# A change to a kernel

A Trainium2 kernel in Tile. Each change is traced through the code before it is run; then its result is given, and at the end why.

## The inputs

From the reference program:

~~~python
D_MODEL = 1024
BATCH = 1
SEQ = 256
DEPTH = 2
CHUNK = 64
Q_BLOCK = 128
ROPE_THETA = 500000.0
HEAD_DIM = 64
MLA_HEADS = 8
DIFF_HEADS = 4
FOX_HEADS = 4
D_MIX = (MLA_HEADS + DIFF_HEADS + FOX_HEADS) * HEAD_DIM
MLA_Q_RANK = 384
MLA_KV_RANK = 256
MLA_NOPE = 64
MLA_ROPE = 32
MLA_V = HEAD_DIM
DIFF_QK = HEAD_DIM // 2
DIFF_V = HEAD_DIM
DIFF_ROT = DIFF_QK // 4
DIFF_W = DIFF_HEADS * HEAD_DIM
FOX_W = FOX_HEADS * HEAD_DIM
IN_SPLITS = (MLA_Q_RANK, MLA_KV_RANK, MLA_ROPE,
             DIFF_W, DIFF_W, DIFF_W,
             FOX_W, FOX_W, FOX_W, FOX_HEADS)
IN_COLS = MLA_Q_RANK + MLA_KV_RANK + MLA_ROPE + 3 * DIFF_W + 3 * FOX_W + FOX_HEADS
N_EXPERTS = 16
N_GROUPS = 4
GROUP_SIZE = N_EXPERTS // N_GROUPS
TOP_K = 2
D_EXPERT = 512
DEEPNORM_ALPHA = (2 * DEPTH) ** 0.25
DEEPNORM_BETA = (8 * DEPTH) ** -0.25
LN_EPS = 1e-5
RMS_EPS = 1e-6
NEG_INF = -1e30
F32 = jnp.float32
D_FF = 2816
FFN_RESIDUAL = 0.5
SSD_HEADS = 16
SSD_HEAD_DIM = 64
SSD_GROUPS = 2
WINDOW = 128
def setup_inputs(seed=0):
    out = dict(first_inputs(seed))
    for name, value in second_inputs(seed + 1).items():
        if name != "x":
            out[name + "_2"] = value
    return out
def setup_inputs(seed=0):
    import zlib
    import numpy as np
    out = dict(_drawn_inputs(seed))
    spreads = {}
    factors = {'mla_q_norm_g': 8.0,
     'mla_kv_norm_g': 3.213,
     'diff_lam_k1': 3.323,
     'diff_subln_g': 2.715,
     'mem_norm_2': 7.332,
     'mem_knorm_2': 8.0,
     'ssd_conv_b_2': 3.858,
     'attn_bqkv_2': 4.569,
     'attn_qnorm_2': 7.84,
     'attn_knorm_2': 8.0,
     'attn_sinks_2': 18.825,
     'attn_bo_2': 4.142,
     'xattn_norm_2': 8.0,
     'xattn_qnorm_2': 8.0}
    for name, (base, spread) in spreads.items():
        noise = np.random.default_rng([zlib.crc32(name.encode()), seed]).standard_normal(out[name].shape)
        drawn = base * np.exp(spread * noise) if base else spread * noise
        out[name] = jnp.asarray(drawn.astype(out[name].dtype))
    for name, factor in factors.items():
        out[name] = (out[name] * factor).astype(out[name].dtype)
    return out
~~~

## The kernel

This version passes the check below. Parts that the changes do not touch are left out, as marked.

~~~python
import math
from contextlib import ExitStack
import numpy as np
import concourse.bass as bass
import concourse.tile as tile
from concourse import mybir
from concourse._compat import with_exitstack
F32 = mybir.dt.float32
F32R = mybir.dt.float32r
I32 = mybir.dt.int32
AF = mybir.ActivationFunctionType
OP = mybir.AluOpType
AX = mybir.AxisListType
P = 128
D = 1024
NEG = -1e30
ALPHA = 4.0 ** 0.25
# ... lines 18 to 24 stand in the diff
CAP = 64
def const_blob():
# ... lines 27 to 29 left out
    parts["ident"] = np.eye(P, dtype=f)
# ... lines 31 to 36 left out
    parts["slot"] = np.broadcast_to(i.astype(f)[None, :] - FAR, (P, P))
    freqs = []
    for rot in (32, 8):
        e = -np.arange(0, rot, 2, dtype=np.float32) / np.float32(rot)
        freqs.append(np.power(500000.0, e.astype(np.float64)).astype(f))
# ... lines 42 to 65 left out
                out[:, k, 2 * P:] = b[:, P:]
    return out.reshape(P, 12 * P)
# ... lines 68 to 88 stand in the diff
        return len(x) < n or x[-n]["left"] == 0
    def _tile(self, ring, x):
        self.rings[ring].append(x)
        name = ("stage", "piece")[ring]
        return self.pools[ring].tile([P, 2048], F32, name=name, tag=name)
# ... lines 94 to 102 stand in the diff
        nc = self.nc
        while self.split < len(self.pieces):
            self._load()
            p = self.pieces[self.split]
            u = self.units[p["u"]]
            if self.split >= upto and (self.limit is not None and self.split >= self.limit
                                       or not p.get("raw") and not self._room(1) or u["tile"] is None):
                break
            assert u["tile"] is not None, p
            if p.get("raw"):
                p["w"] = u["tile"]
                self.split += 1
                continue
            assert self._room(1), p
            a0, a1, b0, b1 = p["r"]
            src = u["tile"][:, a0:a1, b0:b1]
            n = (a1 - a0) * (b1 - b0)
# ... lines 120 to 134 left out
    def take(self, key):
        p = next(p for p in self.pieces if p["key"] == key and not p.get("taken"))
        p["taken"] = True
        self.out.append(p)
        self._split(p["n"] + 1)
        return p["w"]
    def release(self, n=1):
        for p in self.out[:n]:
            (self.units[p["u"]] if p.get("raw") else p)["left"] = 0
        del self.out[:n]
        self._split()
class LayerNorm:
    def __init__(self, k, res, name, gb, tags=None, g=None, plain=False, full=False):
        self.k, self.res, self.gb, self.tags, self.plain, self.full = k, res, gb, tags, plain, full
        n, l = name
        self.g, self.b = (g, None) if full else (k.gcol[n + "_g", l], k.gcol[n + "_b", l])
    def tile(self, t):
        k = self.k
        if self.full:
            if t == 0:
# ... lines 155 to 160 stand in the diff
            if t == 0:
                self.n = k.slot(self.tags[0]).rearrange("p (j n) -> p j n", j=8)
            self.copied = k.plain_t(self.res[:, t, :], t, self.n)
            if t == 0:
                self.hh = k.slot("m5", F32R).rearrange("p (t j f) -> p t j f", t=2, j=8)
                self.hl = k.slot("m2", F32R).rearrange("p (t j f) -> p t j f", t=2, j=8)
            v = self.res[:, t, :].rearrange("p (f j) -> p j f", j=8)
            self.parts = k.split(v, self.hh[:, t], self.hl[:, t])
        else:
            if t == 0:
                self.hi, self.lo = k.xt(self.tags[0]), k.xt(self.tags[1])
            self.copied = k.x_t(self.res[:, t, :], t, self.hi, self.lo, self.g, self.b)
# ... lines 173 to 175 left out
class RmsNorm:
    def __init__(self, k, src, name, tags):
        self.k, self.src, self.tags = k, src, tags
        self.g = k.gcol[name]
    def tile(self, t):
        k = self.k
        if t == 0:
            self.hi, self.lo = k.xt(self.tags[0]), k.xt(self.tags[1])
        k.x_t(self.src[:, t, :], t, self.hi, self.lo, self.g)
# ... lines 185 to 192 left out
        k.rsqrt(r, ss, 1, scale=1.0 / D)
# ... lines 194 to 199 left out
            nc.vector.tensor_scalar(diag, c["ident"], r[:, t:t + 1], None, op0=OP.mult)
# ... lines 201 to 203 left out
class Kern:
    def __init__(self, ctx, tc, I, out, consts_ap, coff, bands_ap, stop=None):
        self.tc, self.nc, self.I, self.out, self.stop = tc, tc.nc, I, out, stop
        pool = lambda name, bufs, **k: ctx.enter_context(tc.tile_pool(name=name, bufs=bufs, **k))
        self.cp = pool("consts", 1)
        self.sp = pool("stage", NSTAGE)
        self.wp = pool("piece", NPIECE)
        self.mp = pool("main", 1)
        self.small = pool("small", 2)
        self.ps = pool("psum", 1, space=bass.MemoryType.PSUM)
        self.dp = pool("dram", 1, space=bass.MemoryType.DRAM)
        self.bands_ap = bands_ap
        nc = self.nc
        nct = sum(n for _, n in coff.values())
        blob = self.cp.tile([P, nct - P], F32, name="blob")
        ident = self.cp.tile([P, P], F32, name="ident")
        self.load_ident = lambda: nc.sync.dma_start(ident, consts_ap[:, 0:P])
        self.load_consts = lambda: nc.sync.dma_start(blob, consts_ap[:, P:])
        self.c = {k: blob[:, o - P:o - P + n] for k, (o, n) in coff.items() if k != "ident"}
        self.c["ident"] = ident
        self.cp.tile([P, 8], F32, name="room")
        self.eps = self.cp.tile([P, 2], F32, name="eps")
# ... lines 226 to 232 stand in the diff
    def acc(self, pair=None):
        if pair is None:
            pair = self.n_acc // 2 % 2
            self.n_acc += 1
        return self.bank("acc" + "ab"[pair], 2)
    def mm(self):
        return self.bank("mm", 3)
    def tp(self):
        return self.bank("tp", 1)
    def m(self, i, dt=F32):
        return self.mp.tile([P, 2080 if i == 2 else 2048], dt, name=f"m{i}", tag=f"m{i}")
    def slot(self, tag, dt=F32):
        if tag[0] == "m":
            return self.m(int(tag[1:]), dt)[:, 0:2048]
# ... lines 247 to 252 stand in the diff
        I, ws = self.I, self.ws
        for l in range(2):
            def w_in(blocks):
                for b0, b1 in blocks:
                    self.plan_block("w_in", I["w_in"][l].rearrange("(p j) n -> p j n", j=8)[:, :, b0:b1], b1 - b0)
            w_in(WIN_BLOCKS[l:3])
            w = I["mla_w_uq"][l].rearrange("(c p) n -> p c n", p=P)
            for c0, c1 in ((0, 2), (2, 3)):
                u = ws.unit(w[:, c0:c1], c1 - c0, 768)
                for c in range(c1 - c0):
                    ws.piece("uq", u, c, c + 1, 0, 768)
            u = ws.unit(I["mla_w_ukv"][l].rearrange("(c p) n -> p c n", p=P), 2, 1024)
# ... lines 265 to 288 stand in the diff
            else:
                self.plan_block("fgn", I["ffn1_wi_2"][0].rearrange("(p j) n -> p j n", j=8)[:, :, 0:512], 512)
# ... lines 291 to 293 left out
        I, ws = self.I, self.ws
# ... lines 295 to 322 left out
        for j0 in range(0, 8, 4):
# ... lines 324 to 332 left out
        I, ws = self.I, self.ws
# ... lines 334 to 359 left out
        ws = self.ws
        for c0 in range(0, nchunk, 2):
# ... lines 362 to 371 left out
    def split(self, src, hi, lo):
# ... lines 373 to 375 left out
        return (self.nc.scalar.activation(hi, src, AF.Copy, scale=g),
                self.nc.vector.scalar_tensor_tensor(lo, src, g, hi.bitcast(F32), op0=OP.mult, op1=OP.subtract))
    def after(self, *ops):
        order = ExitStack()
        for x in ops:
            order.enter_context(self.tc.issue_after(x.ins))
        return order
    def table(self, func):
        self.nc.scalar.activation(self.sm(1, "warm"), self.eps[:, 0:1], func)
    def rsqrt(self, out, in_, eps_col, scale=1.0):
# ... lines 386 to 389 left out
        nc.scalar.activation(t, in_, AF.Sqrt, bias=self.eps[:, eps_col:eps_col + 1], scale=scale)
        nc.vector.tensor_scalar(v, in_, scale, (LN_EPS, RMS_EPS)[eps_col], op0=OP.mult, op1=OP.add)
# ... lines 392 to 396 left out
    def rsqrt1(self, out, in_, eps_col):
# ... lines 398 to 401 left out
        sqrt = nc.scalar.activation(t, in_, AF.Sqrt, bias=self.eps[:, eps_col:eps_col + 1])
# ... lines 403 to 408 left out
    def x_t(self, src, t, hi, lo, g=None, b=None):
        nc = self.nc
        ts = slice(t * P, (t + 1) * P)
# ... lines 412 to 418 stand in the diff
                if b is None:
                    last = self.split_gain(o, g[:, j:j + 1], hi[:, j, ts], lo[:, j, ts])
                elif k % 2:
                    nc.vector.tensor_scalar(o, o, g[:, j:j + 1], b[:, j:j + 1], op0=OP.mult, op1=OP.add)
                else:
                    nc.scalar.activation(o, o, AF.Identity, scale=g[:, j:j + 1], bias=b[:, j:j + 1])
            if g is None or b is not None:
                last = self.split(p.rearrange("p (a b) -> p a b", a=4), hi[:, 4 * q:4 * q + 4, ts], lo[:, 4 * q:4 * q + 4, ts])
        return last
    def plain_t(self, src, t, out):
        nc = self.nc
        for q in range(2):
            p = self.mm()
            for k in range(4):
                nc.tensor.transpose(p[:, k * P:(k + 1) * P], src[:, 4 * q + k:D:8], self.c["ident"])
# ... lines 434 to 464 left out
    def ln_gain(self, res, t, gb):
# ... lines 466 to 474 stand in the diff
        out = [self.gv() for _ in range(2)]
        for k in range(2):
            nc.gpsimd.partition_broadcast(out[k], row[0:1, k, :])
        yield out
    def gain_columns(self, part):
        nc, I = self.nc, self.I
# ... lines 481 to 483 left out
        cols = self.cp.tile([P, sum(n for _, n in names), 8], F32, name=f"gcol{part}")
        k = 0
        for name, n in names:
            ap = I[name]
            (nc.gpsimd if part == 2 else nc.sync).dma_start(cols[:, k:k + n, :], bass.AP(tensor=ap.tensor, offset=ap.offset, ap=[[8, P], [D, n], [1, 8]]))
# ... lines 489 to 495 left out
    def gv(self):
        return self.mp.tile([P, D], F32, name="gv", tag="gv", bufs=2)
    def load_row(self, v, n, offset=0, eng=None):
# ... lines 499 to 524 left out
    def vectors(self, part):
        nc, I = self.nc, self.I
# ... lines 527 to 534 left out
        rows = rows_t[:n_all, 0:P]
# ... lines 536 to 554 left out
        nc.tensor.transpose(p[:, 0:r], rows, self.c["ident"][:r, :r])
# ... lines 556 to 560 left out
            nc.tensor.transpose(p[:, P:P + 8], dx, self.c["ident"][:8, :8])
# ... lines 562 to 618 left out
        nc, I = self.nc, self.I
        res = self.mp.tile([P, 2, D], F32, name="res", tag="res")
# ... lines 621 to 659 left out
    def mixer(self, l, norm, res, steps=None, moe=None):
        nc, I, c, ws = self.nc, self.I, self.c, self.ws
# ... lines 662 to 669 left out
        m2 = self.m(2)
# ... lines 671 to 722 left out
        at = block(0)
# ... lines 724 to 727 left out
        at = block(1)
# ... lines 729 to 742 left out
        for c0 in range(0, 5, 2):
# ... lines 744 to 767 left out
        for t in range(2):
            acc = [self.acc(1 - t), self.acc(1 - t)]
            ts = slice(t * P, (t + 1) * P)
            for k in range(3):
                wh, wl = w[k]
                for nb in range(2):
                    ns = slice(nb * 384, (nb + 1) * 384)
# ... lines 775 to 781 left out
        for t in range(2):
            acc = [self.acc(1 - t), self.acc(1 - t)]
            ts = slice(t * P, (t + 1) * P)
            for k in range(2):
                wh, wl = w[k]
                for nb in range(2):
                    ns = slice(nb * 512, (nb + 1) * 512)
# ... lines 789 to 802 left out
                        nc.tensor.transpose(p[:98, h * P:(h + 1) * P], src[:, t, 4 * g + h, :], c["ident"])
# ... lines 804 to 811 left out
                pr = self.mp.tile([P, 2, 384], F32, name="prob", tag="prob", bufs=2)
# ... lines 813 to 825 left out
        at = block(4)
        if l == 0:
            late(at, moe)
        qkdT = self.m(3)[:, :2048].rearrange("p (k b n) -> p k b n", k=2, b=4)
        for k in range(2):
            for t in range(2):
                p = self.mm()
                for b in range(4):
                    nc.tensor.transpose(p[:, b * P:(b + 1) * P],
                                        qkd[:, k, t, 2 * b:2 * b + 2, :].rearrange("p h d -> p (h d)"), c["ident"])
                nc.scalar.activation(qkdT[:, k, :, t * P:(t + 1) * P], p.rearrange("p (b n) -> p b n", b=4), AF.Copy)
        attend([dict(kind="diff", i=i, q=[qkdT[64 * k:64 * k + 64, 0, i, :] for k in range(2)],
# ... lines 838 to 841 left out
        for k in range(2):
            for t in range(2):
                p = self.mm()
# ... lines 845 to 850 stand in the diff
                     v=[[fv[:, t, 2 * i + k, :] for t in range(2)] for k in range(2)], blk=6 + i) for i in range(2)])
        ln = LayerNorm(self, res, ("ln1", l), None, ("xh",), plain=True)
        def done(t, acc):
            for nb in range(2):
                v = res[:, t, nb * 512:(nb + 1) * 512]
                nc.vector.scalar_tensor_tensor(v, v, ALPHA, acc[t][nb], op0=OP.mult, op1=OP.add)
# ... lines 857 to 866 left out
        nc, I = self.nc, self.I
# ... lines 868 to 896 left out
    def att_scores(self, jb):
        nc = self.nc
        b0, b1 = self.acc(0), self.acc(0)
# ... lines 900 to 908 left out
    def att_softmax(self, jb, neg_lam, pr):
# ... lines 910 to 913 left out
        src = jb["s"]
        part = lambda t, k: pr[:, k, 0:P] if t == 0 else pr[:, k, P:384]
        if jb["kind"] == "fox":
# ... lines 917 to 921 left out
            src = [[part(t, k) for k in range(2)] for t in range(2)]
# ... lines 923 to 951 left out
        pr = jb["p"]
# ... lines 953 to 956 left out
                nc.tensor.transpose(p[:, (0, 1, 2)[b] * P:(b + 1) * P], pr[:, k, b * P:(b + 1) * P], c["ident"])
# ... lines 958 to 982 left out
        self.rsqrt(ss, ss, 1, scale=1.0 / 64)
# ... lines 984 to 994 left out
        nc, I = self.nc, self.I
# ... lines 996 to 1009 left out
    def moe(self, l, res, ln):
        nc, I, c, ws = self.nc, self.I, self.c, self.ws
        n, hh, hl = ln.n, ln.hh, ln.hl
        x = self.slot("m1")
        rows = [x[:, 0:D], x[:, D:2 * D]]
# ... lines 1015 to 1070 left out
        at_pp = nc.tensor.matmul(pp[:, 32:48], c["ones"], sel[:, 16:32], start=False, stop=True)
        posx = self.sm(32, "gposx")
        nc.vector.scalar_tensor_tensor(posx, sel, -FAR, pp[:, 0:32], op0=OP.mult, op1=OP.add)
        pm = [self.mp.tile([P, D], F32R, name="gv", tag="gv", bufs=2) for t in range(2)]
# ... lines 1075 to 1081 left out
        pos = self.sm(48, "gpos")
        nc.vector.tensor_copy(pos, pp[:, 0:48])
        gates = self.sm(32, "ggate")
        gsum = self.sm(2, "ggsum")
        gr = self.sm(2, "ggr")
        nc.vector.tensor_tensor(gates, sel, sc, op=OP.mult)
        nc.vector.tensor_reduce(gsum, gates.rearrange("p (t e) -> p t e", t=2), axis=AX.X, op=OP.add)
        nc.vector.reciprocal(gr, gsum)
        nc.vector.tensor_tensor(gates.rearrange("p (t e) -> p t e", t=2), gates.rearrange("p (t e) -> p t e", t=2),
# ... lines 1091 to 1093 left out
        nc.vector.tensor_reduce(ov, pos[:, 32:48], axis=AX.X, op=OP.max)
        nc.vector.tensor_scalar(ov, ov, CAP + 0.5, None, op0=OP.is_gt)
        nc.vector.tensor_copy(ovi, ov)
# ... lines 1097 to 1103 stand in the diff
                for k in range(2):
                    o = p[:, 256 * k:256 * k + 256]
                    j = j0 + k
                    for t in range(2):
                        m = pm[t][:, 256 * g:256 * g + 256]
                        nc.tensor.matmul(o, hh[:, t, j, :], m, start=(t == 0), stop=False)
                        nc.tensor.matmul(o, hl[:, t, j, :], m, start=False, stop=(t == 1))
                nc.scalar.activation(x[:, j0, :], p[:, 0:256], AF.Identity, scale=g1[:, j0:j0 + 1], bias=b1[:, j0:j0 + 1])
                at = nc.vector.tensor_scalar(x[:, j0 + 1, :], p[:, 256:512], g1[:, j0 + 1:j0 + 2], b1[:, j0 + 1:j0 + 2],
                                             op0=OP.mult, op1=OP.add)
            return at
# ... lines 1115 to 1121 stand in the diff
            for t in range(2):
                nc.tensor.matmul(p[:, 2 * pr:2 * pr + 2], pm[t][:, P * pr:P * pr + P].bitcast(F32),
                                 gates[:, 16 * t + 2 * pr:16 * t + 2 * pr + 2], start=(t == 0), stop=(t == 1))
# ... lines 1125 to 1132 stand in the diff
            for h in range(2):
                w = [ws.take(kind) for _ in range(2)]
                for jj in range(4):
                    j = 4 * h + jj
                    for k in range(2):
                        s = CAP * (2 * (pr % 2) + k)
                        mm = nc.tensor.matmul(o[64 * k:64 * k + 64, :], x[:, j, s:s + CAP], w[k][:, jj, :],
                                              start=(j == 0), stop=(j == 7))
                    if kind == "gate" and j == 0:
                        state["gate"] = mm
# ... lines 1143 to 1149 stand in the diff
        def tr(pr, a):
# ... lines 1151 to 1157 stand in the diff
            y = [self.acc(), self.acc()]
            for h in range(2):
                w = [ws.take("down") for _ in range(2)]
                for cc in range(2):
                    f = 2 * h + cc
                    for nb in range(2):
                        for k in range(2):
# ... lines 1165 to 1171 stand in the diff
            return yt
        def scatter(pr, yt):
            for t in range(2):
                for nb in range(2):
# ... lines 1176 to 1182 stand in the diff
        nxt = None
# ... lines 1184 to 1193 stand in the diff
                with self.after(*([state["gate"]] if pr < 8 else [])):
                    at = tr(pr - 1, pend)
                if pr == 8:
                    with self.after(state["silu"], state["tr"]):
                        ws.go(4)
# ... lines 1199 to 1214 stand in the diff
                ua = gate_or_up("up", pr)
            if pend is not None:
                y = down(pr - 1, at)
            if pr < 8:
                pend = act(pr, ga, ua)
# ... lines 1220 to 1228 stand in the diff
                with self.after(at_act, at_pm):
                    self.gain_columns(2)
# ... lines 1231 to 1266 stand in the diff
                p = self.tp()
                for k in range(4):
                    nc.tensor.transpose(p[:, k * P:(k + 1) * P], a[:, k * P:(k + 1) * P], c["ident"])
                nc.vector.tensor_copy(at, p.rearrange("p (k n) -> p k n", k=4))
                y = [self.mm(), self.mm()]
                for k in range(4):
                    nc.gpsimd.dma_start(w, I["exp_w_down"][l, e].rearrange("(c p) n -> p c n", p=P)[:, k])
                    for nb in range(2):
# ... lines 1275 to 1281 stand in the diff
        n.factor()
        for i in range(2):
            mix = RmsNorm(self, res, ("mix_norm_2", i), ("m0", "m3"))
# ... lines 1285 to 1287 left out
            xn = RmsNorm(self, res, ("xattn_norm_2", i), ("m1", "m2"))
# ... lines 1289 to 1293 left out
            f2 = RmsNorm(self, res, ("ffn2_norm_2", i), ("m0", "m3"))
# ... lines 1295 to 1297 left out
            n = None if i else RmsNorm(self, res, ("ffn1_norm_2", 1), ("xh", "xl"))
# ... lines 1299 to 1301 left out
    def gemm_rows(self, key, nchunk, lhs, first=True, last=True, acc=None, done=None, cuts=(4,)):
        ws = self.ws
# ... lines 1304 to 1306 left out
        for k0, k1 in zip(cuts, cuts[1:]):
            w = [ws.take(key) for _ in range(k0, k1)]
            for t in range(2):
                ts = slice(t * P, (t + 1) * P)
                for k in range(k0, k1):
                    wh, wl = w[k - k0]
                    ah, al = lhs(k)
                    for nb in range(2):
                        ns = slice(nb * 512, (nb + 1) * 512)
# ... lines 1316 to 1324 left out
    def gemm_halves(self, key, lhs, done):
        ws = self.ws
        nb0, nb1 = [[self.acc(k), self.acc(k)] for k in (1, 0)]
        acc = [[nb0[t], nb1[t]] for t in range(2)]
        w = [ws.take(key) for _ in range(4)]
        for nb in range(2):
            ns = slice(nb * 512, (nb + 1) * 512)
# ... lines 1332 to 1340 left out
        for t in range(2):
            ts = slice(t * P, (t + 1) * P)
            for k in range(4):
                wh, wl = w[k]
                ah, al = lhs(4 + k)
                for nb in range(2):
                    ns = slice(nb * 512, (nb + 1) * 512)
# ... lines 1348 to 1351 left out
    def gemm_block(self, key, hi, lo, pair=None, acc=None, done=None):
# ... lines 1353 to 1373 left out
    def add_res(self, res, t, acc, scale=None):
        for nb in range(2):
# ... lines 1376 to 1378 left out
    def ffn(self, res, name, n, nxt, mid=None):
        nc, ws = self.nc, self.ws
# ... lines 1381 to 1384 left out
        m2 = m2x.rearrange("p (b k n) -> p b k n", b=4, k=2)
        m1 = self.m(1, F32R)[:, :2048].rearrange("p (b k n) -> p b k n", b=4, k=2)
        pairs = (0, 1)
        def second(f, t, w, nbs=(0, 1)):
# ... lines 1389 to 1391 left out
            for nb in nbs:
                ns = slice(nb * 512, (nb + 1) * 512)
                at = self.mm3(acc[t][nb], (ah[:, ts], al[:, ts]), (wh[:, 0, ns], wl[:, 0, ns]), f == 0, f == NF - 1)
            return at
        g0, g1 = [[self.acc(k), self.acc(k)] for k in pairs]
        gate = self.gemm_block("fgn", hi, lo, acc=[g0[0], g1[0]])
        up = [g0[1], g1[1]]
        sa = [[m2x[:, 1024 * t + 512 * k:1024 * t + 512 * k + 512] for k in range(2)] for t in range(2)]
        at = []
# ... lines 1401 to 1412 left out
                nc.tensor.transpose(p[:, k * P:(k + 1) * P], a[:, k * P:(k + 1) * P], self.c["ident"])
            ts = slice(t * P, (t + 1) * P)
            self.split(p.rearrange("p (k n) -> p k n", k=4), m1[:, :, 0, ts], m1[:, :, 1, ts])
        acc = [[self.acc(k), self.acc(k)] for k in pairs]
        for f in range(4, NF):
# ... lines 1418 to 1420 left out
            gu = self.mm()
# ... lines 1422 to 1432 left out
            at = (at_pe, *self.split(a, m1[:, f % 4, 0], m1[:, f % 4, 1]))
        w = [ws.take("fo") for _ in range(4)]
        for t in range(2):
            for nbs in ((0, 1),) if nxt else ((0,), (1,)):
# ... lines 1437 to 1440 left out
                for nb in nbs:
                    ns = slice(nb * 512, (nb + 1) * 512)
# ... lines 1443 to 1446 left out
            if nxt:
                nxt.tile(t)
        if nxt:
            nxt.factor()
    def memory(self):
        nc, I = self.nc, self.I
        n = RmsNorm(self, self.mem, ("mem_norm_2", 0), None)
        x = self.m(1)[:, :2048].rearrange("p (j n) -> p j n", j=8)
        for t in range(2):
            for q in range(2):
                p = self.mm()
                for k in range(4):
                    nc.tensor.transpose(p[:, k * P:(k + 1) * P], self.mem[:, t, 4 * q + k:D:8], self.c["ident"])
                for k in range(4):
# ... lines 1461 to 1464 left out
                    else:
                        nc.scalar.activation(o, i, AF.Copy, scale=g)
        n.factor()
        self.mem_r = self.cp.tile([P, 2], F32, name="mem_r")
        nc.vector.tensor_copy(self.mem_r, n.r)
        self.memT = self.dp.tile([P, 2048], F32, name="memT")
        nc.gpsimd.dma_start(self.memT, x.rearrange("p j n -> p (j n)"))
        self.memKV = [self.dp.tile([P, 2048], F32, name=f"memKV{k}") for k in range(2)]
        self.memK = self.dp.tile([P, 2048], F32, name="memK")
# ... lines 1474 to 1498 stand in the diff
        nc.gpsimd.dma_start(m5, self.memKV[0])
        kn = m5.rearrange("p (t h d) -> p t h d", t=2, h=4)
        junk = self.gv()
# ... lines 1502 to 1505 left out
        self.rsqrt(ss.rearrange("p t h -> p (t h)"), ss.rearrange("p t h -> p (t h)"), 1, scale=1.0 / 256)
# ... lines 1507 to 1522 left out
    def xattn(self, res, i, n, nxt):
        nc, I, c = self.nc, self.I, self.c
# ... lines 1525 to 1533 left out
        pt, sc, at = {}, {}, {}
# ... lines 1535 to 1537 left out
        def queries(t, acc):
            junk = self.gv()
            ss = self.sm(4, "xss")
            for h in range(4):
                nc.scalar.activation(junk[:, 0:256], acc[t][h // 2][:, (h % 2) * 256:(h % 2) * 256 + 256], AF.Square,
                                     scale=r[:, t:t + 1], accum_out=ss[:, h:h + 1])
# ... lines 1544 to 1563 left out
        def attend(t):
# ... lines 1565 to 1573 left out
            for b in range(2):
                pb = heads(pr[:, 512 * b:512 * b + 512])
# ... lines 1576 to 1578 left out
                    nc.tensor.transpose(p[:, k * P:(k + 1) * P], pr[:, (4 * b + k) * P:(4 * b + k + 1) * P], c["ident"])
# ... lines 1580 to 1596 left out
        rows = lambda: [[self.acc(t), self.acc(t)] for t in range(2)]
        ws = self.ws
        self.gemm_rows("xq", 8, lambda k: (hi[:, k, :], lo[:, k, :]), acc=rows(), done=queries, cuts=(2,))
        m2 = self.slot("m2")
# ... lines 1601 to 1606 left out
        nc, I, c = self.nc, self.I, self.c
# ... lines 1608 to 1622 left out
        m4, m5 = self.m(4), self.m(5)
# ... lines 1624 to 1627 left out
        acc = self.gemm_block("qkv", hi, lo, 0)
# ... lines 1629 to 1690 left out
                pr = self.mp.tile([P, 2, 384], F32, name="prob", tag="prob", bufs=2)
# ... lines 1692 to 1725 left out
        at = attend(1, biases("m0", 8), "m3")
# ... lines 1727 to 1734 left out
    def ssd(self, res, n, nxt):
        nc, I, c, ws = self.nc, self.I, self.c, self.ws
# ... lines 1737 to 1745 left out
        m4 = self.m(4)
        bcT = m4[:, 0:1024].rearrange("p (b n) -> p b n", b=4)
        cw, cb = self.vec("ssd_conv_w_2"), self.vec("ssd_conv_b_2")
        m5 = self.m(5)
# ... lines 1750 to 1766 left out
            nc.tensor.transpose(p[:, 16 * t:16 * t + 16], dtT[:, t * P:(t + 1) * P], c["ident"][:16, :16])
# ... lines 1768 to 1800 left out
        rows = [x[:, 1536:2048].rearrange("p (h n) -> p h n", h=4) for x in (bandx, m4)]
# ... lines 1802 to 1822 left out
                    nc.tensor.transpose(p[:, k * P:(k + 1) * P], xsT[:, 4 * q + k, t * P:(t + 1) * P], c["ident"])
# ... lines 1824 to 1832 left out
            nc.tensor.transpose(p[:, g * P:(g + 1) * P], bcT[:, g, 0:P], c["ident"])
# ... lines 1834 to 1843 left out
                mq = self.mp.tile([P, 2, 384], F32, name="prob", tag="prob", bufs=2)
# ... lines 1845 to 1914 left out
        nc.scalar.activation(rs, p, AF.Sqrt, bias=self.eps[:, 1:2], scale=1.0 / 512)
# ... lines 1916 to 1924 left out
        def done(t, acc):
            self.add_res(res, t, acc)
            nxt.tile(t)
        self.gemm_rows("eout", 8, lambda k: (yh[:, k, :], yl[:, k, :]), first=False, acc=acc_o, done=done)
        nxt.factor()
WIN_BLOCKS = [(0, 384), (384, 672), (1824, 2212), (672, 1184), (1184, 1440), (1440, 1824)]
@with_exitstack
def kernel_body(ctx: ExitStack, tc: tile.TileContext, I, out, consts, coff, bands, stop=None):
# ... lines 1933 to 1936 left out
_INS = ['x', 'positions', 'ln_in_g', 'ln_in_b', 'w_in', 'mla_q_norm_g', 'mla_kv_norm_g', 'mla_w_uq', 'mla_w_ukv',
        'diff_lam_q1', 'diff_lam_k1', 'diff_lam_q2', 'diff_lam_k2', 'diff_subln_g', 'fox_f_bias', 'w_out', 'ln1_g',
        'ln1_b', 'router_w', 'router_bias', 'exp_w_gate', 'exp_w_up', 'exp_w_down', 'ln2_g', 'ln2_b', 'mem_2',
# ... lines 1940 to 1943 left out
        'xattn_wo_2', 'ffn2_norm_2', 'ffn2_wi_2', 'ffn2_wo_2']
def kernel(**inputs):
# ... lines 1946 to 1952 stand in the diff
        arrays[f"in_{name}_dram"] = a
        I[name] = nc.dram_tensor(f"in_{name}_dram", a.shape, mybir.dt.from_np(a.dtype), kind="ExternalInput").ap()
# ... lines 1955 to 1957 left out
    out = nc.dram_tensor("out_0_dram", (1, 256, D), F32, kind="ExternalOutput").ap()
# ... lines 1959 to 1961 left out
    with _tile.TileContext(nc) as tc:
# ... lines 1963 to 1965 left out
~~~

## The check

Each version is built for the chip and then run in the instruction-level simulator with its race detector on. The run must end, and the outputs must be finite and agree with the reference within bounds. A version can fail by a data race, a semaphore race, a deadlock, NaN or inf, wrong values, a read of memory that it has not written, or a refusal by the build. The simulator fills memory that was never written with NaN and refuses most reads of bytes that still belong to an earlier tile. Tile gives a tile its slot at its first write; tiles of one tag take their slots in the order in which the code first writes them, while other ready work may be reordered; a deadlock over slots is found when the kernel is built.

## Change 1, to the kernel above

~~~diff
--- before.py
+++ after.py
@@ -18,7 +18,7 @@
 LN_EPS = 1e-5
 RMS_EPS = 1e-6
 TWO_PI = 2.0 * math.pi
-NSTAGE = 6
+NSTAGE = 7
 NPIECE = 6
 NF = 22
 FAR = 1024.0
@@ -68,21 +68,27 @@
 def bcast_rows(ap1d, n, offset=0):
     return bass.AP(tensor=ap1d.tensor, offset=ap1d.offset + offset, ap=[[0, P], [1, n]])
 class Stream:
-    def __init__(self, nc, stage_pool, piece_pool):
-        self.nc, self.pools = nc, (stage_pool, piece_pool)
+    def __init__(self, nc, stage_pool, piece_pool, slot):
+        self.nc, self.pools, self.slot = nc, (stage_pool, piece_pool), slot
         self.units, self.pieces, self.out = [], [], []
         self.loaded = self.split = 0
         self.limit = None
         self.rings = ([], [])
+        self.free = []
     def unit(self, ap, a, b):
         self.units.append(dict(ap=ap, a=a, b=b, left=0, tile=None, ring=0, first=len(self.pieces)))
         return len(self.units) - 1
     def piece(self, key, u, a0, a1, b0, b1):
         self.units[u]["left"] += 1
         self.pieces.append(dict(key=key, u=u, r=(a0, a1, b0, b1), left=1, n=len(self.pieces)))
-    def raw(self, key, ap, a, b, ring):
-        self.units.append(dict(ap=ap, a=a, b=b, left=1, tile=None, ring=ring, first=len(self.pieces)))
-        self.pieces.append(dict(key=key, u=len(self.units) - 1, raw=True, n=len(self.pieces)))
+    def raw(self, key, ap, a, b, ring=0, slot=None):
+        self.units.append(dict(ap=ap, a=a, b=b, left=1, tile=None, ring=ring, slot=slot, first=len(self.pieces)))
+        u = len(self.units) - 1
+        if not slot:
+            self.use(key, u)
+        return u
+    def use(self, key, u):
+        self.pieces.append(dict(key=key, u=u, raw=True, n=len(self.pieces)))
     def _room(self, ring):
         n = (NSTAGE, NPIECE)[ring]
         x = self.rings[ring]
@@ -94,9 +100,16 @@
     def _load(self, upto=None):
         while self.loaded < (upto or len(self.units)):
             u = self.units[self.loaded]
-            if not self._room(u["ring"]) or u["ring"] and u["first"] > self.split:
+            if u.get("slot"):
+                if u["slot"] not in self.free:
+                    return
+                self.free.remove(u["slot"])
+                t = self.slot(u["slot"])
+            elif not self._room(u["ring"]) or u["ring"] and u["first"] > self.split:
                 return
-            u["tile"] = self._tile(u["ring"], u)[:, :u["a"] * u["b"]].rearrange("p (a b) -> p a b", a=u["a"])
+            else:
+                t = self._tile(u["ring"], u)
+            u["tile"] = t[:, :u["a"] * u["b"]].rearrange("p (a b) -> p a b", a=u["a"])
             self.nc.sync.dma_start(u["tile"], u["ap"])
             self.loaded += 1
     def _split(self, upto=0):
@@ -155,6 +168,7 @@
                 self.hi, self.lo = k.xt(self.tags[0]), k.xt(self.tags[1])
             k.ln_full(self.res, t, self.gb)
             self.copied = k.x_t(self.res[:, t, :], t, self.hi, self.lo, self.g)
+            self.moved = k.moved
             return
         self.sqrt, self.last = k.ln_norm(self.res, t)
         if self.plain:
@@ -226,7 +240,7 @@
         nc.vector.memset(self.eps[:, 0:1], LN_EPS)
         nc.vector.memset(self.eps[:, 1:2], RMS_EPS)
         self.n_acc = 0
-        self.ws = Stream(nc, self.sp, self.wp)
+        self.ws = Stream(nc, self.sp, self.wp, self.slot)
         self.plan()
     def bank(self, tag, bufs):
         return self.ps.tile([P, 512], F32, name=tag, tag=tag, bufs=bufs)
@@ -247,6 +261,8 @@
         return self.mp.tile([P, 2048], dt, name=tag, tag=tag)
     def xt(self, tag):
         return self.slot(tag, F32R).rearrange("p (j n) -> p j n", j=8)
+    def prob(self):
+        return self.mp.tile([P, 2, 384], F32, name="prob", tag="prob", bufs=2).rearrange("p a b -> p (a b)")
     def sm(self, n, name, dt=F32, bufs=None):
         return self.small.tile([P, n], dt, name=name, tag=name, bufs=bufs)
     def plan(self):
@@ -265,24 +281,36 @@
             for c in range(2):
                 ws.piece("ukv", u, c, c + 1, 0, 1024)
             w_in(WIN_BLOCKS[3:])
+            early = lambda e, tag: ws.raw("gate", I["exp_w_gate"][l, e].rearrange("(p j) n -> p j n", j=8)[:, 0:4], 4, 512,
+                                          slot=tag)
+            first = [early(0, "xl")]
             self.plan_rows("w_out", I["w_out"][l].rearrange("(c p) n -> p c n", p=P), 8)
+            first.append(early(1, "m4"))
             w_mem = I["mem_wkv_2"].rearrange("(p j) n -> p j n", j=8)
             def mem(c0):
                 for j0 in (0, 4):
                     ws.raw("mem", w_mem[:, j0:j0 + 4, c0:c0 + 512], 4, 512, j0 // 4)
             mem(1024 * l)
+            n = 0
+            def expert(key, ap, a, b):
+                nonlocal n
+                ws.raw(key, ap, a, b, n % (NSTAGE + NPIECE) % 2)
+                n += 1
             for k in range(9):
                 if k < 8:
                     for name in ("gate", "up"):
                         for j0 in (0, 4):
                             for e in (2 * k, 2 * k + 1):
+                                if first:
+                                    ws.use("gate", first.pop(0))
+                                    continue
                                 w = I["exp_w_" + name][l, e].rearrange("(p j) n -> p j n", j=8)
-                                ws.raw(name, w[:, j0:j0 + 4], 4, 512, e % 2)
+                                expert(name, w[:, j0:j0 + 4], 4, 512)
                 if k > 0:
                     for c0 in (0, 2):
                         for e in (2 * k - 2, 2 * k - 1):
                             w = I["exp_w_down"][l, e].rearrange("(p c) n -> p c n", c=4)
-                            ws.raw("down", w[:, c0:c0 + 2], 2, 1024, e % 2)
+                            expert("down", w[:, c0:c0 + 2], 2, 1024)
             if l == 0:
                 w = I["w_in"][1].rearrange("(p j) n -> p j n", j=8)
                 self.plan_block("w_in", w[:, :, WIN_BLOCKS[0][0]:WIN_BLOCKS[0][1]], WIN_BLOCKS[0][1] - WIN_BLOCKS[0][0])
@@ -412,7 +440,7 @@
         for q in range(2):
             p = self.mm()
             for k in range(4):
-                nc.tensor.transpose(p[:, k * P:(k + 1) * P], src[:, 4 * q + k:D:8], self.c["ident"])
+                self.moved = nc.tensor.transpose(p[:, k * P:(k + 1) * P], src[:, 4 * q + k:D:8], self.c["ident"])
             for k in range(4 if g is not None else 0):
                 j = 4 * q + k
                 o = p[:, k * P:(k + 1) * P]
@@ -466,9 +494,9 @@
         v = res[:, t, :]
         self.nc.vector.tensor_tensor(v, v, gb[0], op=OP.mult)
         self.nc.vector.tensor_tensor(v, v, gb[1], op=OP.add)
-    def spread_gb(self, g, b, l):
+    def spread_gb(self, g, b, l, tag):
         nc = self.nc
-        row = self.slot("m1").rearrange("p (k d) -> p k d", k=2)
+        row = self.slot(tag).rearrange("p (k d) -> p k d", k=2)
         for k, v in enumerate((g, b)):
             nc.gpsimd.dma_start(row[0:1, k, :], v[l:l + 1, :])
         yield
@@ -845,6 +873,7 @@
                 for h in range(4):
                     nc.tensor.transpose(p[:66, h * P:(h + 1) * P], qkf[:, k, t, h, :], c["ident"])
                 nc.vector.tensor_copy(qkfT[:66, k, :, t * P:(t + 1) * P], p[:66].rearrange("p (b n) -> p b n", b=4))
+        ws.free += ["xl", "m4"]
         self.diff_norm(od, gsub, lam_init, oh, ol, scr[:, 0:512])
         attend([dict(kind="fox", i=i, q=[qkfT[:66, 0, 2 * i + k, :] for k in range(2)],
                      k=[qkfT[:66, 1, 2 * i + k, :] for k in range(2)],
@@ -1097,7 +1126,7 @@
         g1, b1 = self.gcol["ln1_g", l], self.gcol["ln1_b", l]
         xg = []
         def gather(g):
-            x = self.slot(("m0", "m1", "xh", "xl")[g]).rearrange("p (j n) -> p j n", j=8)
+            x = self.slot(("m0", "m1")[g % 2]).rearrange("p (j n) -> p j n", j=8)
             xg.append(x)
             for j0 in range(0, 8, 2):
                 p = self.mm()
@@ -1115,7 +1144,7 @@
         at = gather(0)
         with self.after(at):
             ln.gain(rows)
-        self.memory_gemm(l, 0, "xl", {7: [at_pp]})
+        self.memory_gemm(l, 0, [self.prob()[:, 0:512] for t in range(2)], {7: [at_pp]})
         p = self.tp()
         gsl = self.sm(8, "gsl")
         for pr in range(8):
@@ -1125,8 +1154,7 @@
         pv = p[:, 0:16].rearrange("p (a k) -> p a k", k=2)
         for k in range(2):
             nc.vector.tensor_copy(gsl[64 * k:64 * k + 64, :], pv[64 * k:64 * k + 64, :, k])
-        m4 = self.m(4)
-        aT = m4[:, 0:1024].rearrange("p (b k n) -> p b k n", b=2, k=4)
+        act_t, ptr = [], []
         def gate_or_up(kind, pr):
             x = xg[pr // 2]
             o = self.mm()
@@ -1143,7 +1171,7 @@
                 ws.release(2)
             return o
         def act(pr, ga, ua):
-            a = self.mp.tile([P, 2, 384], F32, name="prob", tag="prob", bufs=2).rearrange("p a b -> p (a b)")[:, 0:512]
+            a = self.prob()[:, 0:512]
             state["silu"] = nc.scalar.activation(a, ga, AF.Silu)
             nc.vector.scalar_tensor_tensor(a, ua, gsl[:, pr:pr + 1], a, op0=OP.mult, op1=OP.mult)
             return a
@@ -1151,7 +1179,9 @@
             p = self.tp()
             for k in range(4):
                 nc.tensor.transpose(p[:, k * P:(k + 1) * P], a[:, k:512:4], c["ident"])
-            x = aT[:, pr % 2]
+            if not act_t:
+                act_t.append(self.slot("m4"))
+            x = act_t[0][:, 512 * (pr % 2):512 * (pr % 2) + 512].rearrange("p (k n) -> p k n", k=4)
             state["tr"] = nc.vector.tensor_copy(x, p.rearrange("p (k n) -> p k n", k=4))
             return x
         def down(pr, x):
@@ -1165,7 +1195,7 @@
                             nc.tensor.matmul(y[nb][64 * k:64 * k + 64, :], x[:, f, 64 * k:64 * k + 64],
                                              w[k][:, cc, nb * 512:(nb + 1) * 512], start=(f == 0), stop=(f == 3))
                 ws.release(2)
-            yt = self.slot("m2", F32R).rearrange("p (k d) -> p k d", k=2)
+            yt = self.slot("xh", F32R).rearrange("p (k d) -> p k d", k=2)
             for nb in range(2):
                 ns = slice(nb * 512, (nb + 1) * 512)
                 self.split(y[nb], yt[:, 0, ns], yt[:, 1, ns])
@@ -1176,7 +1206,7 @@
                     ns = slice(nb * 512, (nb + 1) * 512)
                     o = self.mm()
                     for k in range(2):
-                        state["scatter"] = nc.tensor.matmul(o, ptr[:, pr, t * P:(t + 1) * P], yt[:, k, ns], start=(k == 0),
+                        state["scatter"] = nc.tensor.matmul(o, ptr[0][:, pr, t * P:(t + 1) * P], yt[:, k, ns], start=(k == 0),
                                                             stop=(k == 1))
                     nc.vector.scalar_tensor_tensor(res[:, t, ns], res[:, t, ns], 1.0 if pr else ALPHA, o, op0=OP.mult,
                                                    op1=OP.add)
@@ -1184,10 +1214,10 @@
         state = {}
         pend = None
         for pr in range(9):
-            if pr == 2:
+            if pr == 4:
                 more = nc.values_load(ovi[0:1, 0:1], min_val=0, max_val=1)
                 with self.tc.If(more > 0):
-                    self.moe_more(l, res, pos, gates, m4[:, 1024:2048], aT[:, 0])
+                    self.moe_more(l, res, pos, gates, hh, hl, g1, b1, act_t[0][:, 1024:2048])
             if pr < 8:
                 ga = gate_or_up("gate", pr)
             if pend is not None:
@@ -1199,16 +1229,18 @@
             if pr == 0:
                 gather(1)
             if pr == 1:
-                gather(2)
-                gather(3)
-                ptr = self.slot("m5", F32R).rearrange("p (a n) -> p a n", a=8)
+                ptr.append(self.slot("xl", F32R).rearrange("p (a n) -> p a n", a=8))
                 for q in range(0, 8, 2):
                     p = self.mm()
                     for k in range(2):
                         for t in range(2):
                             nc.tensor.transpose(p[:, 256 * k + P * t:256 * k + P * t + P],
                                                 pm[t][:, P * (q + k):P * (q + k) + P].bitcast(F32), c["ident"])
-                    nc.scalar.activation(ptr[:, q:q + 2, :], p.rearrange("p (a n) -> p a n", a=2), AF.Copy)
+                    nc.scalar.activation(ptr[0][:, q:q + 2, :], p.rearrange("p (a n) -> p a n", a=2), AF.Copy)
+            if pr == 2:
+                gather(2)
+            if pr == 4:
+                gather(3)
             if pr > 1:
                 scatter(pr - 2, y)
             if pr < 8:
@@ -1220,9 +1252,6 @@
             else:
                 nxt = LayerNorm(self, res, ("ln2", l), gb, ("xh", "xl"), self.gcol["ffn1_norm_2", 0] if l else None, full=True)
                 scatter(7, y)
-                nxt.tile(0)
-                ready = nxt.copied
-                nxt.tile(1)
             if pr == 6:
                 ws.hold("fgn" if l else "w_in")
             if pr == 0 and l == 0:
@@ -1231,36 +1260,53 @@
                     for _ in self.vectors(1):
                         pass
             if pr == 5:
-                rows = self.spread_gb(I["ln2_g"], I["ln2_b"], l)
+                rows = self.spread_gb(I["ln2_g"], I["ln2_b"], l, "m2")
                 next(rows)
             if pr == 6:
                 gb = next(rows)
-        self.memory_gemm(l, 1, "m0", after={0: [state["scatter"]]}, out_after=ready)
-        with self.after(*ready):
+        m0 = self.slot("m0")
+        with self.after(state["silu"]):
+            self.table(AF.Sqrt)
+        def first(at):
+            with self.after(at):
+                nxt.tile(0)
+            return nxt.moved
+        at = self.memory_gemm(l, 1, [m0[:, 512 * t:512 * t + 512] for t in range(2)], {0: [state["scatter"]]}, first, l)
+        with self.after(at):
+            nxt.tile(1)
+        self.memory_out(nxt.copied)
+        with self.after(*nxt.copied):
             ws.go()
         return nxt
-    def moe_more(self, l, res, pos, gates, w, at):
+    def moe_more(self, l, res, pos, gates, hh, hl, g1, b1, act):
         nc, I, c = self.nc, self.I, self.c
-        xt = [self.gv() for _ in range(2)]
-        m0 = self.slot("m0")
-        a, s = m0[:, 0:512], m0[:, 512:1024]
+        m1 = self.slot("m1")
+        x, w = m1[:, 0:1024].rearrange("p (j n) -> p j n", j=8), m1[:, 1024:2048]
+        a, s = act[:, 0:512], act[:, 512:1024]
+        at = self.prob()[:, 0:512].rearrange("p (k n) -> p k n", k=4)
+        ident = self.sm(P, "identr", F32R, bufs=1)
+        nc.vector.tensor_copy(ident, c["ident"])
         og = self.sm(32, "mog")
         nc.vector.scalar_tensor_tensor(og, pos[:, 0:32], CAP - 0.5, gates, op0=OP.is_gt, op1=OP.mult)
         for t in range(2):
             for q in range(2):
                 p = self.mm()
                 for k in range(4):
-                    nc.tensor.transpose(p[:, k * P:(k + 1) * P], res[:, t, 4 * q + k:D:8], c["ident"])
-                nc.vector.tensor_copy(xt[t][:, 512 * q:512 * q + 512], p)
-        for e in range(16):
-            for t in range(2):
+                    j = 4 * q + k
+                    nc.tensor.matmul(p[:, k * P:(k + 1) * P], hh[:, t, j, :], ident, start=True, stop=False)
+                    nc.tensor.matmul(p[:, k * P:(k + 1) * P], hl[:, t, j, :], ident, start=False, stop=True)
+                for k in range(4):
+                    j = 4 * q + k
+                    nc.vector.tensor_scalar(x[:, j, :], p[:, k * P:(k + 1) * P], g1[:, j:j + 1], b1[:, j:j + 1],
+                                            op0=OP.mult, op1=OP.add)
+            for e in range(16):
                 gu = [self.mm(), self.mm()]
                 for k, name in enumerate(("exp_w_gate", "exp_w_up")):
                     for j in range(0, 8, 2):
                         nc.gpsimd.dma_start(w.rearrange("p (j n) -> p j n", j=2),
                                             I[name][l, e].rearrange("(p j) n -> p j n", j=8)[:, j:j + 2])
                         for i in range(2):
-                            nc.tensor.matmul(gu[k], xt[t][:, (j + i) * P:(j + i + 1) * P], w[:, i * 512:(i + 1) * 512],
+                            nc.tensor.matmul(gu[k], x[:, j + i, :], w[:, i * 512:(i + 1) * 512],
                                              start=(j + i == 0), stop=(j + i == 7))
                 nc.scalar.activation(s, gu[0], AF.Silu)
                 nc.vector.scalar_tensor_tensor(a, gu[1], og[:, 16 * t + e:16 * t + e + 1], s, op0=OP.mult, op1=OP.mult)
@@ -1275,7 +1321,7 @@
                         nc.tensor.matmul(y[nb], at[:, k, :], w[:, nb * 512:(nb + 1) * 512], start=(k == 0), stop=(k == 3))
                 for nb in range(2):
                     ns = slice(nb * 512, (nb + 1) * 512)
-                    nc.vector.scalar_tensor_tensor(res[:, t, ns], y[nb], 1.0 / ALPHA, res[:, t, ns], op0=OP.mult, op1=OP.add)
+                    nc.vector.tensor_tensor(res[:, t, ns], y[nb], res[:, t, ns], op=OP.add)
     def block2(self, res, ln):
         n = RmsNorm(self, res, ("ffn1_norm_2", 0), None)
         n.hi, n.lo = ln.hi, ln.lo
@@ -1474,25 +1520,32 @@
     def memory_load(self, tag):
         self.mem_t = self.slot(tag)
         self.nc.gpsimd.dma_start(self.mem_t, self.memT)
-    def memory_gemm(self, k, b, tag, after={}, out_after=()):
-        o = self.slot(tag)[:, 0:D].rearrange("p (t d) -> p t d", t=2)
-        acc = [self.acc(), self.acc()]
+    def memory_gemm(self, k, b, out, after={}, mid=None, pair=None):
+        acc = [self.acc(pair), self.acc(pair)]
         x = self.mem_t.rearrange("p (j n) -> p j n", j=8)
         with ExitStack() as order:
             for j in range(8):
+                if j == 4 and mid:
+                    order.enter_context(self.after(mid(at)))
                 if j in after:
                     order.enter_context(self.after(*after[j]))
                 if j % 4 == 0:
                     w = self.ws.take("mem")
                 for t in range(2):
-                    self.nc.tensor.matmul(acc[t], x[:, j, t * P:(t + 1) * P], w[:, j % 4, :], start=(j == 0), stop=(j == 7))
+                    at = self.nc.tensor.matmul(acc[t], x[:, j, t * P:(t + 1) * P], w[:, j % 4, :], start=(j == 0), stop=(j == 7))
                 if j % 4 == 3:
                     self.ws.release()
-        with ExitStack() as order:
-            order.enter_context(self.after(*out_after))
+        self.mem_out = (k, b, acc, out)
+        if not mid:
+            self.memory_out()
+        return at
+    def memory_out(self, after=()):
+        k, b, acc, out = self.mem_out
+        with self.after(*after):
             for t in range(2):
-                self.nc.scalar.activation(o[:, t, :], acc[t], AF.Copy, scale=self.mem_r[:, t:t + 1])
-        self.nc.gpsimd.dma_start(self.memKV[k].rearrange("p (t d) -> p t d", t=2)[:, :, b * 512:(b + 1) * 512], o)
+                self.nc.scalar.activation(out[t], acc[t], AF.Copy, scale=self.mem_r[:, t:t + 1])
+        for t in range(2):
+            self.nc.gpsimd.dma_start(self.memKV[k][:, 1024 * t + 512 * b:1024 * t + 512 * b + 512], out[t])
     def memory_keys(self):
         nc = self.nc
         m5 = self.m(5)[:, :2048]
@@ -1946,7 +1999,7 @@
     import concourse.bacc as _bacc
     import concourse.tile as _tile
     from concourse.bass_utils import run_bass_kernel_spmd as _run
-    nc = _bacc.Bacc("TRN2", target_bir_lowering=False, num_devices=1)
+    nc = _bacc.Bacc("TRN2", target_bir_lowering=False, num_devices=1, dynamic_dma_scratch_size=8192)
     arrays, I = {}, {}
     for name in _INS:
         a = np.ascontiguousarray(inputs[name])
~~~

### Trace

1. The diff in order.
 - `NSTAGE` 6 to 7.
 - `Stream` gains `slot`, `free` and `use`; `_load` can fill main-pool tags.
 - `LayerNorm` keeps `moved`.
 - `prob()` and the plan: two gate units go early into `xl` and `m4`, and the others alternate rings by `n % 13 % 2`.
 - `x_t` records its last transpose; `spread_gb` takes a tag; the mixer frees `xl` and `m4`.
 - `gather` alternates `m0`/`m1`; memory output 0 goes to two `prob` tiles.
 - `aT` becomes `act_t` (`m4`), `yt` moves to `xh`, `ptr` to `xl`, and the overflow branch to pr 4.
 - The tail interleaves `nxt.tile` with the second memory product.
 - `moe_more` is rebuilt from `hh`, `hl`; `memory_out` is split off; DMA scratch is 8192.

2. Space. A stage tile is 2048 × 4 = 8192 bytes per partition, so one more costs 8192. The Trainium skill's SBUF page gives 224 KiB active less a 16 KiB descriptor scratch; a scratch of 8192 returns the same 8192. The new `identr` is 128 × 4 = 512 bytes with `bufs=1`. Net growth is 512 bytes. The blob width and several tiles are left out, so the total cannot be formed; this stays a small open risk.

3. Do the early units match the takes? Unit order is `early(0,"xl")`, the `w_out` units, `early(1,"m4")`, `mem`. An early unit adds no piece; `ws.use("gate", first.pop(0))` adds one at k=0, j0=0 for e=0, then e=1. `gate_or_up` at pr 0, h=0 takes two and indexes `w[k]`, so k=0 is expert 0 and k=1 expert 1, both with j 0..3. The order agrees.

4. Can `_load` stick on an early unit? It returns while the tag is not in `free`. Units behind it are `w_out` and later; units before it are the layer's `w_in`, `uq` and `ukv`. `ws.free += ["xl", "m4"]` precedes the fox attention, and `w_out` is consumed after that, so the first `w_out` take finds both tags and `_load` proceeds. Layer 1 appends the tags again. The assert `u["tile"] is not None` then holds.

5. Could the sync queue block on `m4`? That DMA is queued after all `w_out` loads. Even if the old `m4` lives until the output product, that product needs only loads issued earlier. Which older tiles hold `xl` and `m4` is left out; a later write of those tags in the mixer tail is not visible. In the printed tail the plain `LayerNorm` takes the slots `xh`, `m5` and `m2`, not `xl` or `m4`.

6. Rings. n = 0..12 gives 0,1,0,…,0: seven in ring 0 and six in ring 1; n=13 starts again at 0. That is exactly 7 stage and 6 piece slots. A ring-1 load waits for `first > self.split` to clear; raw pieces advance `split` as soon as they are loaded, and `_split` loops back to `_load`. Takes and releases are in pairs, so at most two are out in an expert step, below either ring's depth. No sticking point.

7. Gathers. pr uses `xg[pr // 2]`. gather(0) writes `m0`, read at pr 0 and 1; gather(1) writes `m1` in pr 0, after `ln.gain(rows)`, whose rows were in `m1`. gather(2) rewrites `m0` in pr 2 (last reader pr 1); gather(3) rewrites `m1` in pr 4 (last reader of `xg[1]` pr 3). First reads are at pr 4 and pr 6. `hh` (`m5`) and `hl` (`m2`) are thus needed to pr 4. `m5` is no longer overwritten by `ptr`, and `m2` goes to `spread_gb` only at pr 5.

8. `xl`, `m4` and `xh`: `ptr` writes `xl` at pr 1 after pr 0's gate read expert 0. `act_t` first appears in `tr(0)` at pr 1, after the gate weight in `m4` was read. `yt` in `xh` replaces the normalised tile that `moe` uses earlier. `nxt` writes `xh`/`xl` after `scatter(7, y)` has been written in code. Each later tile follows all the earlier one's accesses.

9. `prob` has two buffers. Does `moe_more` deadlock on them while `pend` is alive? At the start of pr 4 the live one is act(3); act(2) was consumed by `tr(2)` in pr 3. `at` takes act(2)'s buffer and finishes inside the branch; act(4) follows `tr(3)`. No cycle. The memory outputs take both buffers before act(0), which waits for the DMA from the one whose buffer it takes, and that DMA depends on nothing in act(0).

10. `moe_more` values. At pr 4, scatters 0 and 1 have run, and scatter(0) multiplied `res` by ALPHA, so adding y with no 1/ALPHA is right. `res` is no longer the expert input, so x is rebuilt: `hh[:, t, j, :]` is [token, f]; times identity it gives [f, token], and `g1[:, j]` holds gain 8p+j. Four start/stop groups run one after another in one bank. The PSUM page says a start clears bits, not data, over the bank, and finished groups are not accumulated again, so earlier columns survive. `m1` holds x in 0:1024 and w in 1024:2048; `xg[1]` is finished by then. `a`, `s` use `m4` 1024:2048, while `act_t` data is in 0:1024. `e` is now nested in `t`, and the body's existing indentation fits.

11. Operands. `ident` and `hh` are both F32R; x and w are both F32. DVE reads at most one PSUM tensor in each new op. `out[t]` is SBUF, and the DMAs go SBUF to DRAM. The columns `1024*t + 512*b` equal the old (t, d) view.

12. Tail. `acc(l)` banks stay held from the second memory product until `memory_out`. Do `nxt.tile(0)` or `tile(1)` need them? `x_t` uses `self.mm()`, so no. Edges: at j=4 the tile-0 transposes follow `at` (j=3), products j≥4 follow `moved`, and tile 1 follows the last product. `at` exists before `mid(at)` runs. `memory_out(nxt.copied)` puts the ACT copies behind tile 1's split. All edges point forward. `m0` was last read at pr 5, so the output reuse is free. `gv` tiles of `pm` end at pr 4, and `gb` writes them at pr 6.

13. `mem_t` must survive the whole step; its tag is left out. It was already alive past writes of m0, m1, m2, m4, m5, xh and xl, and the change adds no other 8 KiB main tag, so it keeps its place.

14. The riskiest new accesses are the early loads into `xl` and `m4`, closed by the unit order of step 4 and by takes preceding `ptr` and `act_t`. No fault was found in the printed lines. What remains open is the 512 bytes and the unseen mixer lines. The forecast is a pass.

Verdict before the run: it passes the check (chance of passing: 77 in 100).

### Result

The version passed the check.

## Why change 1 passed

A near version deadlocked:

~~~text
DeadlockException: Deadlock detected!
Tile m5_974 (needed by I-975, InstMemset from kernel.py::843) is waiting for a slot of tag 'm5' (without tag= or offset=, a tile's tag is its name) of pool 'main' (bufs=1); all of that tag's slots are held by m5_520.
Tile xl_578 (needed by I-579, InstDMACopy from kernel.py::109) is waiting for a slot of tag 'xl' (without tag= or offset=, a tile's tag is its name) of pool 'main' (bufs=1); all of that tag's slots are held by xl_152.
Tile m4_763 (needed by I-775, InstActivation from kernel.py::826) is waiting for a slot of tag 'm4' (without tag= or offset=, a tile's tag is its name) of pool 'main' (bufs=1); all of that tag's slots are held by m4_580.
[cut]
~~~

From that version to this one (the hunks that bear on the fault; 7 others are left out):

~~~diff
--- before.py
+++ after.py
@@ -75,4 +75,5 @@
         self.limit = None
         self.rings = ([], [])
+        self.free = []
     def unit(self, ap, a, b):
         self.units.append(dict(ap=ap, a=a, b=b, left=0, tile=None, ring=0, first=len(self.pieces)))
@@ -101,4 +102,7 @@
             u = self.units[self.loaded]
             if u.get("slot"):
+                if u["slot"] not in self.free:
+                    return
+                self.free.remove(u["slot"])
                 t = self.slot(u["slot"])
             elif not self._room(u["ring"]) or u["ring"] and u["first"] > self.split:
@@ -278,7 +282,9 @@
                 ws.piece("ukv", u, c, c + 1, 0, 1024)
             w_in(WIN_BLOCKS[3:])
-            first = [ws.raw("gate", I["exp_w_gate"][l, e].rearrange("(p j) n -> p j n", j=8)[:, 0:4], 4, 512, slot=tag)
-                     for e, tag in ((0, "xl"), (1, "m4"))]
+            early = lambda e, tag: ws.raw("gate", I["exp_w_gate"][l, e].rearrange("(p j) n -> p j n", j=8)[:, 0:4], 4, 512,
+                                          slot=tag)
+            first = [early(0, "xl")]
             self.plan_rows("w_out", I["w_out"][l].rearrange("(c p) n -> p c n", p=P), 8)
+            first.append(early(1, "m4"))
             w_mem = I["mem_wkv_2"].rearrange("(p j) n -> p j n", j=8)
             def mem(c0):
@@ -868,4 +874,5 @@
                     nc.tensor.transpose(p[:66, h * P:(h + 1) * P], qkf[:, k, t, h, :], c["ident"])
                 nc.vector.tensor_copy(qkfT[:66, k, :, t * P:(t + 1) * P], p[:66].rearrange("p (b n) -> p b n", b=4))
+        ws.free += ["xl", "m4"]
         self.diff_norm(od, gsub, lam_init, oh, ol, scr[:, 0:512])
         attend([dict(kind="fox", i=i, q=[qkfT[:66, 0, 2 * i + k, :] for k in range(2)],
~~~

The most exposed access is the pair of early gate loads into `xl` and `m4`, main-pool tags with one slot each that the mixer also uses. Tiles of one tag get their slot in the order of their first writes in the code. A load that `_load` emits ahead of the mixer's own use of the tag therefore goes first, and is freed only when `moe` reads it, after the mixer.

The passing version stops this: `_load` returns while `u["slot"] not in self.free`, and `ws.free += ["xl", "m4"]` comes only just before `self.diff_norm(...)` and the fox attention. It also plans `early(1, "m4")` after the `w_out` rows, so no `w_out` load stands behind the `m4` load.

The near version lacked the test and planned both units before `w_out`. Its message shows `xl_578`, needed by DMA I-579, waiting on `xl_152`, and `m4_763`, needed by an activation, waiting on `m4_580`. The number just after `xl_578` and I-579 makes `m4_580` likely the early expert tile, holding the slot that the mixer still needed. The message is cut and does not print the whole cycle; the `m5` wait is likely a consequence. The slot rule is stated with the check; the holders come from the message.

On a chip. No chip run of this version is shown, and a pass in the simulator leaves that open.

The trace in hindsight. The forecast was right. Step 4 named the test that decides it, the return while the tag is not in `free`; it looked at the append coming before the fox attention and before the first `w_out` take, and did not weigh that it also comes after the mixer's own first writes of `m4`, which is what the slot order needs. Step 5 added that `early(1,"m4")` is queued after the `w_out` loads. Step 5 rested on left-out lines for the older holders of `xl` and `m4`, step 13 for the tag of `mem_t`, and step 2 for the total space; the build and the run settle these for the simulator. Step 14 credits unit order and the later takes, and leaves out the `free` test that step 4 had named.

To carry over. When a prefetch stream borrows single-slot tags that other code still uses, check that its first write is emitted, in code order, after the last other first write that must precede it, and that loads needed to free the tag are not planned behind it.
